# A change to a kernel

A Trainium2 kernel in raw Bass for eight cores. Each change is traced through the code before it is run; then its result is given, and at the end why.

## The inputs

From the reference program:

~~~python
D_MODEL = 2048
BATCH = 4
SEQ = 2048
DEPTH = 1
DEC_BATCH = 32
DEC_SEQ = 4
PAST_LEN = 8192
HEAD_DIM = 128
H_A = 8
H_B = 4
C_B = 128
H_M = 4
W_A = H_A * HEAD_DIM
W_B = H_B * C_B
W_M = H_M * HEAD_DIM
MIX_WIDTH = W_A + W_B + W_M
D_FF = 5632
DILATED = ((128, 1), (512, 4), (2048, 16))
WIN_MAX = 2048
BLK = 128
CHUNK = 128
N_MEM = 256
N_BUCKETS = 32
REL_MAX_DIST = WIN_MAX
EPS = 1e-6
SCALE = HEAD_DIM ** -0.5
IN_SPLITS = (W_A, 2 * W_A, 3 * W_A, 3 * W_A + W_B, 3 * W_A + 2 * W_B)
IN_WIDTH = 3 * W_A + 2 * W_B + W_M
def setup_inputs(seed: int = 0) -> dict:
    key = jax.random.key(seed)
    keys = iter(jax.random.split(key, 40))
    def nrm(shape, scale=1.0):
        return scale * jax.random.normal(next(keys), shape, jnp.float32)
    def gain(shape):
        return 1.0 + 0.05 * nrm(shape)
    w_buf = min(WIN_MAX, PAST_LEN)
    return {
        'x_prompt': nrm((BATCH, SEQ, D_MODEL)),
        'x_sample': nrm((DEC_BATCH, DEC_SEQ, D_MODEL)),
        'cache_win_k': nrm((DEPTH, DEC_BATCH, w_buf, H_A, HEAD_DIM)),
        'cache_win_v': nrm((DEPTH, DEC_BATCH, w_buf, H_A, HEAD_DIM)),
        'cache_mem_k': nrm((DEPTH, DEC_BATCH, N_MEM, H_M, HEAD_DIM)),
        'cache_mem_v': nrm((DEPTH, DEC_BATCH, N_MEM, H_M, HEAD_DIM)),
        'mem_prompt': nrm((BATCH, N_MEM, D_MODEL)),
        'rel_bias': nrm((N_BUCKETS, H_A), 0.5),
        'g_ffn1': gain((DEPTH, D_MODEL)),
        'w1_gate': nrm((DEPTH, D_MODEL, D_FF), D_MODEL ** -0.5),
        'w1_up': nrm((DEPTH, D_MODEL, D_FF), D_MODEL ** -0.5),
        'w1_down': nrm((DEPTH, D_FF, D_MODEL), D_FF ** -0.5),
        'g_mix': gain((DEPTH, D_MODEL)),
        'w_in': nrm((DEPTH, D_MODEL, IN_WIDTH), D_MODEL ** -0.5),
        'g_qa': gain((DEPTH, HEAD_DIM)),
        'g_ka': gain((DEPTH, HEAD_DIM)),
        'g_sgu': gain((DEPTH, H_B, C_B)),
        'w_sgu': nrm((DEPTH, H_B, CHUNK, CHUNK), CHUNK ** -0.5),
        'b_sgu': 1.0 + 0.1 * nrm((DEPTH, H_B, CHUNK)),
        'g_qm': gain((DEPTH, HEAD_DIM)),
        'g_mem': gain((DEPTH, D_MODEL)),
        'w_mem_kv': nrm((DEPTH, D_MODEL, 2 * W_M), D_MODEL ** -0.5),
        'g_km': gain((DEPTH, HEAD_DIM)),
        'g_mix_out': gain((DEPTH, MIX_WIDTH)),
        'w_out': nrm((DEPTH, MIX_WIDTH, D_MODEL), MIX_WIDTH ** -0.5),
        'g_ffn2': gain((DEPTH, D_MODEL)),
        'w2_gate': nrm((DEPTH, D_MODEL, D_FF), D_MODEL ** -0.5),
        'w2_up': nrm((DEPTH, D_MODEL, D_FF), D_MODEL ** -0.5),
        'w2_down': nrm((DEPTH, D_FF, D_MODEL), D_FF ** -0.5),
    }
~~~

## The kernel

This version passes the check below. Parts that the changes do not touch are left out, as marked.

~~~python
import contextlib
import numpy as np
import concourse.bass as bass
import concourse.mybir as mybir
from concourse.bass_utils import run_bass_kernel_spmd
F32 = mybir.dt.float32
BF16 = mybir.dt.bfloat16
AF = mybir.ActivationFunctionType
ALU = mybir.AluOpType
AX = mybir.AxisListType
NCORES = 8
D = 2048
# ... lines 13 to 15 left out
TP = 1024
TS = 16
T = TP + TS
# ... lines 19 to 38 left out
        self.off = off
# ... lines 40 to 55 left out
class Banks:
    def __init__(self):
        self.use = list(range(8))
        self.turn = 0
        self.n = 0
        self.count = {}
        self.holder = [None] * 8
        self.bank = {}
        self.full = {}
        self.freed = {}
    def take(self, label, by, b):
# ... lines 67 to 69 left out
        before = self.holder[b]
        self.count[by] = self.count.get(by, 0) + 1
# ... lines 72 to 75 left out
def item_parts(t):
    if t in (0, 1):
        q0, k0 = (0, 7) if t == 0 else (256, 9)
    elif t in (6, 7):
# ... lines 80 to 82 left out
    if t in (2, 3, 8, 9):
        out = []
        for i in range(2):
            r = (t % 2) * 2 + i
            half = 0 if t < 4 else 1
            for j, ct in enumerate((1, 2) if half == 0 else (3, 2)):
                out.append((i * 256 + j * 128, 128, ct * 512 + r, 4, half * 512 + r, 4))
        return out
    return [(i * 64, 64, (t - 4) * 8 + i, 16, (t - 4) * 8 + i, 16) for i in range(8)]
class Kernel:
    NW = 53000
    def __init__(self, nc, stack):
        self.nc = nc
        self.st = stack
        self.banks = Banks()
# ... lines 98 to 100 left out
    def declare(self):
        def din(name, shape):
            return self.nc.dram_tensor(name, list(shape), F32, kind="ExternalInput").ap()
        def dout(name, shape):
            return self.nc.dram_tensor(name, list(shape), F32, kind="ExternalOutput").ap()
        def dscr(name, shape, dt):
            return self.nc.dram_tensor(name, list(shape), dt).ap()
        self.xpT, self.xmT, self.memT = din("xpT", [NCH, 128, T]), din("xmT", [NCH, 128, TP]), din("memT", [NCH, 128, 256])
# ... lines 109 to 114 left out
        self.yT = dout("yT", [NCH, 128, T])
        self.o_wkT, self.o_wv = dout("o_wkT", [8, 128, TP]), dout("o_wv", [4, 8, 128, 256])
# ... lines 117 to 119 left out
        self.kvp_k, self.kvp_v = dscr("kvp_k", [8, 128, TP], BF16), dscr("kvp_v", [8, TP, 128], BF16)
        self.kvl_v = dscr("kvl_v", [8, TP, 128], BF16)
        self.mkv = dscr("mkv", [128, 2048], BF16)
        self.hscr = dscr("hscr", [NCH, 128, T], F32)
    def layout(self):
        nc, st = self.nc, self.st
        self.PS = [st.enter_context(nc.psum_tensor("ps%d" % i, [128, 512], F32))[:, :] for i in range(8)]
        self.arena = st.enter_context(nc.sbuf_tensor("arena", [128, self.NW], F32))
        def at(off):
            return Alloc(self.arena, off, self.NW)
        al = at(0)
# ... lines 131 to 134 left out
        self.RST = [al([T], F32) for _ in range(2)]
# ... lines 136 to 140 left out
        self.CATS = al([NCH, TS], BF16)
        wr_off = al.off
        self.WR = [al([NCH, 256], BF16) for _ in range(4)]
        at_wr = at(wr_off)
        self.WP = [at_wr([32, 128], BF16) for _ in range(4)]
        a_off = al.off
        self.RA = al([NCH, T], BF16)
        b_off = al.off
        self.RB = al([NCH, T], BF16)
        r_off = al.off
        self.R = al([NCH, T], F32)
        free_off = al.off
        self.ACTB, self.WD, spare = {}, {}, {}
        for p, off in (("P0", b_off), ("P1", a_off), ("P2", a_off)):
            al = at(off)
            self.ACTB[p] = al([8, T], BF16)
            self.WD[p] = [al([8, 128], BF16) for _ in range(4)]
            spare[p] = al.off
        self.XN = {"P0": self.RA, "P1": self.RB, "P2": self.RB}
        self.CAT = self.RA
        al = at(spare["P0"])
        self.memN = al([NCH, 256], BF16)
        assert al.off <= r_off
        al = at(free_off)
# ... lines 165 to 170 left out
        al = at(free_off)
        self.KS = al([8, TS], F32)
        self.vsa = al([1024], F32)
        kv_off = al.off
        self.Zp = [al([348], F32) for _ in range(6)]
        self.nb = [al([TP], BF16) for _ in range(2)]
        self.vb = [al([4, 256], BF16) for _ in range(2)]
        al = at(kv_off)
# ... lines 179 to 186 left out
        al = at(spare["P1"])
# ... lines 188 to 191 left out
        assert al.off <= b_off
        al = at(r_off)
        self.KT = al([8, 2 * TP], BF16)
        self.V1 = [al([9, 128], BF16) for _ in range(2)]
        self.V4 = [al([3, 4, 128], BF16) for _ in range(2)]
        self.V16 = [al([16, 128], BF16) for _ in range(2)]
        self.PB = [al([NPB], F32) for _ in range(2)]
# ... lines 199 to 210 stand in the diff
        self.mkT = al([4, 256], BF16)
        self.mvtok = al([2, 512], BF16)
        al = at(free_off)
        self.vf = [al([4, 256], F32) for _ in range(2)]
        self.vbf = [al([4, 256], BF16) for _ in range(2)]
        z_off = al.off
        al = at(free_off)
# ... lines 218 to 220 left out
        assert al.off <= z_off
        al = at(z_off)
        self.Z = [al([512], F32) for _ in range(6)]
        al = at(z_off)
        self.u = [al([TP], F32) for _ in range(2)]
        self.obf = [al([512], F32) for _ in range(2)]
        al = at(z_off)
        self.hb = [al([T], F32) for _ in range(2)]
    def semaphores(self):
        def sem(name):
            return self.st.enter_context(self.nc.semaphore(name))
        self.cst_in, self.const_set = sem("cst_in"), sem("const_set")
        self.psum_full = sem("psum_full")
        self.freed_by = {n: sem("freed_" + n) for n in ("act", "dve", "st", "sma", "smd")}
        self.act_freed, self.dve_freed, self.st_freed = self.freed_by["act"], self.freed_by["dve"], self.freed_by["st"]
        self.sma_freed, self.smd_freed = self.freed_by["sma"], self.freed_by["smd"]
# ... lines 237 to 255 left out
        self.mc_in, self.kt_in, self.kt2_in, self.mkv_in, self.wt_set = sem("mc_in"), sem("kt_in"), sem("kt2_in"), sem("mkv_in"), sem("wt_set")
        self.vbf_set = sem("vbf_set")
        self.vf_out, self.vbf_out = [sem("vf_out%d" % i) for i in range(2)], [sem("vbf_out%d" % i) for i in range(2)]
        self.zsq_set, self.rsv_set, self.vtok_set = sem("zsq_set"), sem("rsv_set"), sem("vtok_set")
        self.catb_set = sem("catb_set")
        self.zn_set, self.zn_out = sem("zn_set"), [sem("zn_out%d" % i) for i in range(6)]
# ... lines 262 to 265 left out
        self.catn_set, self.cats_set, self.catg_set = sem("catn_set"), sem("cats_set"), sem("catg_set")
# ... lines 267 to 286 left out
    def tables(self):
        self.plan = self.mix_plan()
        self.steps = {"P0": {}, "P1": {}, "P2": {}}
        m = self.steps["P0"]
        for j in range(8):
            m.setdefault(4 + j, []).append(("mx", j))
            m.setdefault(5 + j, []).append(("mst", j))
        m.setdefault(14, []).append(("mrs", 0))
        m.setdefault(15, []).append(("mrc", 0))
        for s in range(2):
            for j, name in enumerate(("mk", "mksq", "mkst", "mkrs", "mkn")):
                m.setdefault(17 + 5 * s + j, []).append((name, s))
            m.setdefault(28 + 2 * s, []).append(("mv", s))
        c = self.steps["P1"]
        unit, places = 0, []
        for g0, gn in FGROUPS:
            for _ in range(gn):
                unit += 2
                places.append(unit)
            for _ in range(8):
                unit += 1
                places.append(unit)
        self.n_places = len(places)
        def place(at):
            return min(i for i, v in enumerate(places) if v >= at)
        for s in range(10):
            c.setdefault(place(3 + 4 * s), []).append(("qp", s))
        k = place(3 + 4 * 9)
        for j, name in enumerate(("qz", "qsq", "qst", "qrs", "qn", "new", "newp", "newx", "newr")):
            c.setdefault(k + 1 + j, []).append((name, 0))
        first, last = unit // 2 - 8, unit - 24
        tile_at = [place(first + (last - first) * i // 84) for i in range(84)]
        for i in range(40):
            c.setdefault(tile_at[i], []).append(("kt", i))
            c.setdefault(tile_at[44 + i], []).append(("vt", i))
        for hf in range(2):
            c.setdefault(tile_at[19 + 20 * hf] + 1, []).append(("lg", hf))
            c.setdefault(tile_at[19 + 20 * hf] + 2, []).append(("lgx", hf))
        assert k + 5 < tile_at[0] and tile_at[39] + 2 < tile_at[44] and tile_at[83] + 1 < self.n_places - 8
        c.setdefault(tile_at[83] + 1, []).append(("fin", 0))
        self.tile_place = {}
        for pl, names in c.items():
# ... lines 329 to 337 left out
        def slab(key, src):
            self.slab_of[key] = len(self.slab_src)
            self.slab_src.append(src)
        for p, wgu in (("P0", self.w1gu), ("PK", None), ("P1", self.w1gu), ("X", None), ("O", None), ("P2", self.w2gu)):
            if p == "PK":
# ... lines 343 to 349 stand in the diff
                    slab((p, s), self.wout[s])
# ... lines 351 to 371 left out
    def pe(self, e):
        self.n_sq = 0
        self.n_sq_used = 0
        self.n_rstd = 0
# ... lines 376 to 378 left out
        self.sq_no, self.sq_free, self.rstd_no, self.rst_no = {}, {}, {}, {}
# ... lines 380 to 429 left out
    def free(self, e, before):
        if before is not None:
            by, count = before
            e.wait_ge(self.freed_by[by], count)
    def group(self, e, label, by, b=None):
        bank, before = self.banks.take(label, by, b)
        self.free(e, before)
        return self.PS[bank]
    def complete(self, m, label):
        m.then_inc(self.psum_full, 1)
        self.banks.n += 1
        self.banks.full[label] = self.banks.n
    def bank_of(self, label):
        return self.PS[self.banks.bank[label]]
# ... lines 444 to 456 left out
    def square_act(self, e, key, src, n):
        s = self.sq_no[key]
        if s >= 3:
            used, count = self.sq_free[s - 3]
            e.wait_ge(used, count)
# ... lines 462 to 467 left out
        for ti in range(len(tiles)):
# ... lines 469 to 504 left out
    def ffn_pe(self, e, p, tiles, norm, nxt, stat_banks):
# ... lines 506 to 511 left out
        for gi, (g0, gn) in enumerate(FGROUPS):
            for f, ti in self.units(p, gi, tiles):
# ... lines 514 to 520 left out
                for k in range(2):
                    label = (p, "gu"[k], f, ti)
# ... lines 523 to 545 left out
            for ds in range(8):
                for j in range(2):
                    d = self.wd_of[p, g0, ds * 2 + j]
                    e.wait_ge(self.wd_in[d % 4], 16 * (d // 4 + 1))
                    for ti, (t0, n) in enumerate(tiles):
                        if ds == 0 and j == 0:
                            e.wait_ge(self.dve_freed, self.banks.freed[p, "u", g0 + gn - 1, ti])
                        label = (p, "d", g0, ds * 2 + j, ti)
# ... lines 554 to 670 left out
        for ti, (t0, n) in enumerate(T3):
# ... lines 672 to 849 left out
        for ti, (t0, n) in enumerate(T2):
            self.rst_act(e, "n0", ti, t0, n)
    def rstd_act(self, e, label, n, used):
        k = self.rstd_no[label]
        r = self.rstd[k % 3][:, :n]
        if used is not None and k - self.rstd_base >= 3:
            e.wait_ge(used, k - self.rstd_base - 2)
        e.wait_ge(self.psum_full, self.banks.full[label])
        e.activation(out=r, in_=self.bank_of(label)[:, :n], func=AF.Ln, bias=self.epsc[:, 0:1], scale=1.0).then_inc(self.act_freed, 1)
        e.wait_ge(self.act_freed, self.banks.freed[label])
        e.activation(out=r, in_=r, func=AF.Exp, scale=-0.5).then_inc(self.rstd_set, 1)
    def prev_dve(self, e):
# ... lines 862 to 866 left out
        e.tensor_copy(out=self.XNS, in_=self.RA[:, :, TP:T]).then_inc(self.xns_set, 1)
# ... lines 868 to 907 left out
    def prev_sp(self, e):
        for j in range(8):
            e.wait_ge(self.sq_full, self.sq_no["n1P", 2 * j + 1, 2] + 1)
            e.dma_start(out=self.R[:, 2 * j:2 * j + 2, 0:TP], in_=self.xmT[2 * j:2 * j + 2].rearrange("c p t -> p c t")).then_inc(self.x_in[j], 16)
# ... lines 912 to 941 left out
    def smp_pe(self, e, name, i):
# ... lines 943 to 977 left out
        elif name == "kt":
# ... lines 979 to 983 left out
            K = self.tile[i % 6]
# ... lines 985 to 1054 left out
    def smp_dve(self, e, name, i):
        zq, zsr, qsh = self.zq, self.zsr[:TS, :], self.qsh
        g3 = lambda a: a.rearrange("p (g c) -> p g c", g=4)
        if name == "qz":
# ... lines 1059 to 1062 left out
            e.tensor_tensor(out=zq, in0=self.bank_of("qc")[:, 0:256].rearrange("p (a b) -> p a b", a=16),
                            in1=self.RST[1][:, TP:T].unsqueeze(1).to_broadcast([128, 16, TS]), op=ALU.mult).then_inc(self.smd_freed, 1)
# ... lines 1065 to 1107 left out
        elif name == "fin":
# ... lines 1109 to 1120 left out
            e.tensor_tensor(out=self.CATS[:, 0:8, :], in0=O[:, 0:128].rearrange("p (h q) -> p h q", h=8), in1=den[:, 0:8, :], op=ALU.mult)
            e.tensor_tensor(out=self.CATS[:, 12:16, :], in0=O[:, 128:192].rearrange("p (h q) -> p h q", h=4), in1=den[:, 8:12, :],
                            op=ALU.mult).then_inc(self.smd_freed, 1)
            e.tensor_copy(out=self.CATS[:, 8:12, :], in_=zq[:, 12:16, :]).then_inc(self.smd_freed, 1)
# ... lines 1125 to 1128 left out
    def mix_items(self):
        out = [("QM", h, ti) for h in range(4) for ti in range(2)]
        for h in range(8):
            out += [(kind, h, ti) for kind in ("K", "Q") for ti in range(2)]
        return out
    def item_slab(self, kind, h):
        return self.slab_of["X", {"QM": 16, "K": 4, "Q": 0}[kind] + h // 2]
    def mix_plan(self):
# ... lines 1137 to 1211 stand in the diff
            if kind in ("v", "w"):
                s, b = i // 8, i % 8
# ... lines 1214 to 1219 left out
                if kind == "w" and i == 0:
                    self.banks.use = [0, 1, 2]
# ... lines 1222 to 1228 left out
            elif kind == "rs":
# ... lines 1230 to 1234 left out
                self.banks.use = list(range(8))
# ... lines 1236 to 1247 left out
            elif kind == "mix":
                e.wait_ge(self.wt_set, 1)
                e.wait_ge(self.vtok_set, 2 * (i // 2 + 1))
                for ti in range(2):
                    ps = self.group(e, ("mix", i, ti), "dve")
# ... lines 1253 to 1255 left out
                    self.complete(m, ("mix", i, ti))
            elif kind == "z":
# ... lines 1258 to 1263 stand in the diff
                for ko in range(NCH):
                    m = e.matmul(ps, lhsT=self.WR[q % 4][:, ko, (h % 2) * 128:(h % 2) * 128 + 128], rhs=XN[:, ko, t0:t0 + n],
# ... lines 1266 to 1268 left out
            elif kind == "st":
                ps = self.group(e, ("sz", i), "act")
# ... lines 1271 to 1277 stand in the diff
                e.wait_ge(self.zn_set, i + 1)
                for mt in range(2):
                    ps = self.group(e, ("ms", i, mt), "act")
                    m = e.matmul(ps, lhsT=self.mkT[:, h, mt * 128:(mt + 1) * 128], rhs=self.CAT[:, 12 + h, ti * 512:ti * 512 + 512], start=True, stop=True)
                    self.complete(m, ("ms", i, mt))
            elif kind == "mo":
# ... lines 1284 to 1289 left out
                ps = self.group(e, ("mo", i), "dve")
                for mt in range(2):
                    m = e.matmul(ps, lhsT=self.mvtok[:, mt, h * 128:(h + 1) * 128], rhs=self.Pt[(2 * i + mt) % 4], start=(mt == 0), stop=(mt == 1))
                self.complete(m, ("mo", i))
            elif kind == "a":
                self.attn_pe(e, i)
            elif kind == "cs":
                c, ti = self.early_square(i)
                n = T3[ti][1]
                label, by, over = self.square_group(i)
                first, last = c in (0, 8, 12), c in (5, 11, 15)
                if first:
                    self.group(e, label, by, 3)
                m = self.square_pe(e, ("cat", c, ti), self.bank_of(label), n, over, first, last)
# ... lines 1304 to 1311 stand in the diff
        e.wait_ge(self.dve_freed, self.banks.freed["rsx"])
        self.rstd_base = 24
        for kind, i in self.plan:
            s, b = i // 8, i % 8
            if kind == "v":
# ... lines 1317 to 1319 left out
                    e.wait_ge(self.vbf_set, 4 * (u - 1))
                e.wait_ge(self.psum_full, self.banks.full["v", s, b])
# ... lines 1322 to 1327 stand in the diff
                e.activation(out=self.zsv[:, b, :], in_=self.bank_of(("w", s, b))[:, 0:256], func=AF.Identity,
                             scale=self.rsc[:, b:b + 1]).then_inc(self.act_freed, 1)
# ... lines 1330 to 1334 left out
                e.activation(out=ssv, in_=ssv, func=AF.Exp, scale=-0.5).then_inc(self.rsv_set, 1)
            elif kind == "z":
# ... lines 1337 to 1343 stand in the diff
                        e.wait_ge(self.vf_out[j], 64)
                        e.wait_ge(self.vbf_out[j], 128)
                if i >= 2:
                    e.wait_ge(self.psum_full, self.banks.full["mo", i - 2])
# ... lines 1348 to 1350 left out
            elif kind == "mo":
                r = self.rden[i % 2]
                if i >= 2:
                    e.wait_ge(self.dve_freed, self.banks.freed["mo", i - 2])
# ... lines 1355 to 1360 left out
            elif kind == "cq":
                c, ti = self.early_square(i)
                t0, n = T3[ti]
# ... lines 1364 to 1371 stand in the diff
            elif kind == "cn":
                label = ("cm", i) if i < 3 else ("cb", i - 3)
# ... lines 1374 to 1383 stand in the diff
                e.activation(out=r, in_=r, func=AF.Exp, scale=-0.5).then_inc(self.rstd_set, 1)
    def mix_dve(self, e):
        rst = self.RST[1]
# ... lines 1387 to 1393 stand in the diff
            s, b = i // 8, i % 8
# ... lines 1395 to 1400 left out
            elif kind == "w":
# ... lines 1402 to 1404 left out
                if i in (8, 12):
                    e.wait_ge(self.vtok_set, i // 4 - 1)
# ... lines 1407 to 1409 left out
            elif kind == "wn":
                b = i % 2 * 4
                e.wait_ge(self.rsv_set, 2 * i + 2)
                e.tensor_tensor(out=self.vtok[i // 2][:, b:b + 4].rearrange("p b (g c) -> p (b g) c", g=2),
                                in0=self.zsv[:, b:b + 4].rearrange("p b (g c) -> p (b g) c", g=2),
                                in1=self.ssv[:, 2 * b:2 * b + 8].unsqueeze(2).to_broadcast([128, 8, 128]), op=ALU.mult).then_inc(self.vtok_set, 1)
            elif kind == "u":
                g, ti = i // 2, i % 2
# ... lines 1418 to 1425 stand in the diff
                e.tensor_tensor(out=self.u[g % 2][:, t0:t0 + n], in0=self.bank_of(("U", g, ti)), in1=rst[:, t0:t0 + n], op=ALU.mult).then_inc(self.dve_freed, 1)
            elif kind == "mix":
                for ti, (t0, n) in enumerate(T2):
                    label = ("mix", i, ti)
                    e.wait_ge(self.psum_full, self.banks.full[label])
                    if i:
                        e.wait_ge(self.catb_set, 2 * i + ti - 1)
                    e.scalar_tensor_tensor(out=self.obf[ti].rearrange("p (j t) -> p j t", j=4), in0=self.bank_of(label).rearrange("p (j t) -> p j t", j=4),
                                           scalar=self.cst[:, C_GSGU + i:C_GSGU + i + 1],
                                           in1=self.bsgu[:, i * 128:(i + 1) * 128].unsqueeze(1).to_broadcast([128, 4, 128]),
# ... lines 1436 to 1447 stand in the diff
                e.wait_ge(self.psum_full, self.banks.full["z", i])
                e.tensor_tensor(out=self.Z[i % 6], in0=self.bank_of(("z", i)), in1=rst[:, T2[ti][0]:T2[ti][0] + 512], op=ALU.mult).then_inc(self.dve_freed, 1)
            elif kind == "zn":
                part, h, ti = items[i]
                t0 = T2[ti][0]
                k = self.rstd_no["sz", i]
                z, r = self.Z[i % 6], self.rstd[k % 3]
                e.wait_ge(self.rstd_set, k + 1)
                if part == "QM":
# ... lines 1457 to 1467 stand in the diff
            elif kind == "mo":
                h, ti = i // 2, i % 2
                e.wait_ge(self.rdm_set, i + 1)
                e.wait_ge(self.psum_full, self.banks.full["mo", i])
# ... lines 1472 to 1478 stand in the diff
                for c in range(12, 16) if i < 3 else range(8, 12):
                    x = e.scalar_tensor_tensor(out=self.CAT[:, c, t0:t0 + n], in0=self.CAT[:, c, t0:t0 + n], scalar=self.cst[:, C_G + 32 + c:C_G + 33 + c],
                                               in1=self.rstd[k % 3][:, :n], op0=ALU.mult, op1=ALU.mult)
                x.then_inc(self.catn_set, 1)
            elif kind == "cg":
                t0, n = T3[i]
                e.wait_ge(self.psum_full, self.banks.full["ca", i])
                e.tensor_copy(out=self.RST[0][:, t0:t0 + n], in_=self.bank_of(("ca", i))[:, :n]).then_inc(self.smd_freed, 1)
                for c in range(6):
                    x = e.tensor_scalar(out=self.CAT[:, c, t0:t0 + n], in0=self.CAT[:, c, t0:t0 + n], scalar1=self.cst[:, C_G + 32 + c:C_G + 33 + c],
                                        scalar2=None, op0=ALU.mult)
                x.then_inc(self.catg_set, 1)
    def mix_sp(self, e):
# ... lines 1492 to 1510 left out
        e.dma_start(out=self.KT[:, 0:6, 0:TP], in_=self.kvp_k[0:6].rearrange("h d t -> d h t")).then_inc(self.kt_in, 16)
        self.head_sp(e, 0)
        self.head_sp(e, 1)
        items = self.mix_items()
        for i, (kind, h, ti) in enumerate(items):
# ... lines 1516 to 1524 stand in the diff
    def head_sp(self, e, h):
        i = h % 2
        if h >= 2:
            used, count = self.pt_free[10 * (h - 2) + 9]
            e.wait_ge(used, count)
# ... lines 1530 to 1539 left out
    def attn_pe(self, e, t):
        if t == 0:
            self.banks.use = [0, 1, 2, 3]
            self.act_before = self.banks.count["act"]
# ... lines 1544 to 1546 left out
        if t < 83:
            if t < 80:
                h = t // 10
                if t % 10 == 0:
                    self.head_wait(e, h)
                    e.wait_ge(self.zn_set, 8 + 4 * (h + 1))
# ... lines 1553 to 1555 left out
                for c, n, k0, ks, q0, qs in item_parts(t % 10):
                    m = e.matmul(ps[:, c:c + n], lhsT=self.KT[:, h, k0:k0 + 127 * ks + 1:ks], rhs=self.CAT[:, h, q0:q0 + (n - 1) * qs + 1:qs],
                                 start=True, stop=True)
                self.complete(m, ("s", t))
            if t >= 3:
                b = t - 3
                h, it = b // 10, b % 10
                i, half = h % 2, 0 if it < 4 else 1
                pt = self.Pt[b % 4]
                if it == 0 or it == 4:
                    e.wait_ge(self.od_zero, 2 * h + half + 1)
                e.wait_ge(self.pt_set, b + 1)
                if it not in (4, 5):
                    O, Dn = self.PS[4 + half], self.PS[6 + half]
                    for c, n, k0, ks, q0, qs in item_parts(it):
# ... lines 1571 to 1575 left out
                    q0 = item_parts(it)[0][4] - half * 512
                    for j in range(2):
                        if it in (0, 1, 6, 7):
# ... lines 1579 to 1583 left out
                    if it == 9:
# ... lines 1585 to 1590 left out
                else:
                    r0 = (it - 4) * 8
                    for hf in range(2):
# ... lines 1594 to 1599 left out
                        if hf == 0 and it == 5:
# ... lines 1601 to 1604 left out
    def attn_dve(self, e, t):
        if t == 0:
# ... lines 1607 to 1609 left out
                e.memset(self.PS[6 + half][:, :], 0.0).then_inc(self.od_zero, 1)
# ... lines 1611 to 1617 stand in the diff
                if it == 0:
# ... lines 1619 to 1623 left out
                if it in (0, 1, 6, 7):
                    c = B_1A if it == 0 else B_1B
                    e.scalar_tensor_tensor(out=tm, in0=ps, scalar=SCALE, in1=pb[:, c:c + 512], op0=ALU.mult, op1=ALU.add).then_inc(self.dve_freed, 1)
                else:
# ... lines 1628 to 1634 stand in the diff
        e.wait_ge(self.den_set, 2 * h + half + 1)
        e.tensor_tensor(out=self.CAT[:, h, half * 512:half * 512 + 512], in0=self.PS[4 + half][:, :], in1=self.rden[half], op=ALU.mult).then_inc(self.half_set, 1)
# ... lines 1637 to 1640 left out
    def attn_act(self, e, t):
        if t < 84:
            if t < 80:
                e.wait_ge(self.dve_freed, self.banks.freed["s", t])
                if t >= 4:
                    used, count = self.pt_free[t - 4]
                    e.wait_ge(used, count)
                e.activation(out=self.Pt[t % 4], in_=self.tmp[t % 2], func=AF.Exp).then_inc(self.pt_set, 1)
            for half, lag in ((0, 9), (1, 13)):
                if t >= lag and (t - lag) % 10 == 0 and (t - lag) // 10 < 8:
                    self.half_act(e, (t - lag) // 10, half)
    def half_act(self, e, h, half):
        if h == 0:
            e.wait_ge(self.dve_freed, self.banks.freed["mo", 7])
# ... lines 1655 to 1660 left out
    def late_pe(self, e):
        for ti in range(3):
            label = ("cl", ti)
            self.group(e, label, "dve")
            for c in (6, 7):
# ... lines 1666 to 1687 stand in the diff
    def out_group(self, e, m, ti, part, chunks):
        t0, n = T3[ti]
        q = self.slab_of["O", m // 2]
        if m % 2 == 0 and ti == 0 and part == "ob":
            e.wait_ge(self.wr_in[q % 4], 16 * (q // 4 + 1))
        if m == 0 and part == "ob":
            e.wait_ge(self.catn_set, 3 + ti + 1)
        ps = self.group(e, (part, m, ti), "dve")
        for ko in chunks:
            mm = e.matmul(ps[:, :n], lhsT=self.WR[q % 4][:, ko, (m % 2) * 128:(m % 2) * 128 + 128], rhs=self.CAT[:, ko, t0:t0 + n],
                          start=(ko == chunks[0]), stop=(ko == chunks[-1]))
        self.complete(mm, (part, m, ti))
        self.slab_end[q] = self.banks.n
    def out_act(self, e):
        e.wait_ge(self.half_set, 16)
        for ti, (t0, n) in enumerate(T3):
            for c in (6, 7):
                self.square_act(e, ("cat", c, ti), self.CAT[:, c, t0:t0 + n], n)
        for ti, (t0, n) in enumerate(T3):
# ... lines 1707 to 1711 left out
        for m in range(16):
            for ti, (t0, n) in enumerate(T3):
                e.wait_ge(self.hr_set, 3 * m + ti + 1)
                self.xn_act(e, "n2", m, t0, n, ti)
# ... lines 1716 to 1723 stand in the diff
            for c in (6, 7):
# ... lines 1725 to 1735 stand in the diff
        t0, n = T3[ti]
        if ti == 0:
            e.wait_ge(self.h_in[m % 2], 16 * (m // 2 + 1))
        e.wait_ge(self.psum_full, self.banks.full["ob", m, ti])
        e.tensor_tensor(out=self.R[:, m, t0:t0 + n], in0=self.bank_of(("ob", m, ti))[:, :n], in1=self.hb[m % 2][:, t0:t0 + n],
                        op=ALU.add).then_inc(self.dve_freed, 1)
# ... lines 1742 to 1753 left out
    def out_sp(self, e):
# ... lines 1755 to 1760 stand in the diff
                e.wait_ge(self.dve_freed, self.banks.freed["ob", m - 2, 2])
# ... lines 1762 to 1780 left out
def make_in_maps(inputs):
# ... lines 1782 to 1785 left out
    def gl(v):
        return v.reshape(NCH, 128).T
# ... lines 1788 to 1802 left out
    cst[:, C_GSGU:C_GSGU + 4] = g_sgu.T
    cst[:, C_GMEM:C_GMEM + 16] = gl(f("g_mem")[0])
    for i, name in enumerate(("g_ffn1", "g_mix", "g_mix_out", "g_ffn2")):
# ... lines 1806 to 1808 left out
    for t in range(4):
        for dl, dil in enumerate((1, 4, 16)):
# ... lines 1811 to 1846 left out
        for half in range(2):
# ... lines 1848 to 1856 left out
    for c in range(NCORES):
        b, half = c // 2, c % 2
        ctile = np.empty((80, 128, 1024), np.float32)
        for s in range(4):
            n = 4 * c + s
            rows = [np.arange(1920, 2048)] + [1536 + 4 * key + t for t in range(4)] + [16 * key + t for t in range(4)]
            for j, r in enumerate(rows):
# ... lines 1864 to 1868 left out
        xpT = np.concatenate([xp[b, 0:TP], xs], axis=0).T.reshape(NCH, 128, T)
# ... lines 1870 to 1888 left out
        b, half = c // 2, c % 2
# ... lines 1890 to 1908 left out
~~~

## The check

Each version is built for the chip and then run in the instruction-level simulator with its race detector on. The run must end, and the outputs must be finite and agree with the reference within bounds. A version can fail by a data race, a semaphore race, a deadlock, NaN or inf, wrong values, a read of memory that it has not written, or a refusal by the build. The simulator fills memory that was never written with NaN and refuses most reads of bytes that still belong to an earlier tile.

## Change 1, to the kernel above

~~~diff
--- before.py
+++ after.py
@@ -199,12 +199,16 @@
         self.WT = al([4, 128], BF16)
         self.bsgu = al([512], F32)
         assert al.off <= free_off
-        al = at(r_off)
+        al = at(r_off + 6 * TP)
         self.zsv = al([8, 256], F32)
+        assert al.off <= r_off + 8 * TP
+        al = at(a_off + 4 * (T // 2))
         self.vtok = [al([8, 256], BF16) for _ in range(2)]
+        assert al.off <= a_off + 8 * (T // 2)
+        al = at(a_off + 11 * (T // 2))
         self.zsq = al([256], F32)
         self.ssv = al([16], F32)
-        assert al.off <= r_off + 5 * TP
+        assert al.off <= a_off + 12 * (T // 2)
         al = at(r_off + 6 * TP)
         self.mc = al([NMC - M_TRIU], F32)
         al = at(r_off + 7 * TP)
@@ -343,7 +347,7 @@
                 for s in range(8):
                     slab((p, s), self.win[4 + s])
             elif p == "X":
-                for s in (8, 9, 10, 11, 16, 17, 4, 0, 5, 1, 6, 2, 7, 3, 14, 15, 12, 13):
+                for s in (8, 9, 10, 11, 16, 17, 4, 0, 5, 1, 14, 15, 12, 13, 6, 2, 7, 3):
                     slab((p, s), self.win[s])
             elif p == "O":
                 for s in range(8):
@@ -1137,75 +1141,83 @@
         plan, done = [], 0
         def att(n):
             nonlocal done
-            for t in range(done, min(done + n, 84)):
+            for t in range(done, min(done + n, 85)):
                 plan.append(("a", t))
-            done = min(done + n, 84)
+            done = min(done + n, 85)
+        before, behind, squares = [], [], 0
+        def slot_squares(now):
+            nonlocal before, behind, squares
+            for name, k in behind:
+                plan.append((name, k))
+            behind = []
+            for k in before:
+                plan.append(("cs", k))
+                if k < 24 and k % 4 == 3:
+                    plan.append(("cn", k // 4))
+                    behind.append(("cv", k // 4))
+                if k >= 24 and k % 6 == 5:
+                    behind.append(("cg", (k - 24) // 6))
+            before = list(range(squares, min(42, squares + now)))
+            for k in before:
+                plan.append(("cq", k))
+            squares += len(before)
+        def z_slot(i):
+            plan.append(("z", i))
+            if i not in (24, 25) and i >= 2:
+                plan.append(("st", i - 2))
+            if i not in (24, 25, 26) and i >= 3:
+                plan.append(("zn", i - 3))
         for v in range(32):
             plan.append(("v", v))
             if v == 2:
                 plan.append(("rs", 0))
-        for i in range(40):
-            plan.append(("z", i))
-            if i >= 2:
-                plan.append(("st", i - 2))
-            if i >= 3:
-                plan.append(("zn", i - 3))
+        for i in range(24):
+            z_slot(i)
             if 5 <= i < 13:
                 plan.append(("ms", i - 5))
             if 6 <= i < 14:
                 plan.append(("mo", i - 6))
             if i >= 16:
                 att(3 if i % 2 == 0 else 2)
-        squares = 0
-        def behind(k):
-            plan.append(("cs", k))
-            if k < 12 and k % 4 == 3:
-                plan.append(("cn", k // 4))
-            if 12 <= k < 30 and k % 6 == 5:
-                plan.append(("cg", (k - 12) // 6))
-            if k >= 30 and k % 4 == 1:
-                plan.append(("cn", 3 + (k - 30) // 4))
-        before = []
-        def slot_squares(now):
-            nonlocal before, squares
-            for k in before:
-                behind(k)
-            before = list(range(squares, min(42, squares + now)))
-            for k in before:
-                plan.append(("cq", k))
-            squares += len(before)
         for v in range(24):
             plan.append(("w", v) if v < 16 else ("u", v - 16))
             if v < 2:
-                plan.append(("st", 38 + v))
+                plan.append(("st", 22 + v))
             if v < 3:
-                plan.append(("zn", 37 + v))
-            slot_squares(0 if v < 3 else 1 if v < 16 else 3 if v == 16 else 2)
+                plan.append(("zn", 21 + v))
+            slot_squares(1 if 3 <= v < 15 else 0)
             att(v % 2)
             if 5 <= v < 18 and v % 4 == 1:
                 plan.append(("wn", (v - 5) // 4))
             if v >= 19 and v % 2 == 1:
                 plan.append(("mix", (v - 19) // 2))
-        assert squares == 30
-        att(1)
-        plan.append(("mix", 3))
-        for k in range(8):
-            slot_squares(0 if k < 2 else 2)
+        for i in range(24, 40):
+            z_slot(i)
+            if i == 24:
+                plan.append(("mix", 3))
+            slot_squares(2 if 26 <= i < 32 else 0)
+            att(1 if i < 28 else 2 if i < 30 or i % 2 else 3)
+        for j in range(20):
+            if j < 2:
+                plan.append(("st", 38 + j))
+            if j < 3:
+                plan.append(("zn", 37 + j))
+            slot_squares(2 if j < 9 else 0)
             att(1)
-        slot_squares(0)
-        att(84)
+            if 4 <= j < 19:
+                plan.append(("ob", j - 4))
+        att(85)
         assert squares == 42
         return plan
     def early_square(self, k):
-        if k < 12:
-            return 12 + k % 4, k // 4
-        if k < 30:
-            return (k - 12) % 6, (k - 12) // 6
-        return 8 + (k - 30) % 4, (k - 30) // 4
+        if k < 24:
+            return (12 if k < 12 else 8) + k % 4, k % 12 // 4
+        return (k - 24) % 6, (k - 24) // 6
     def square_group(self, k):
         ti = self.early_square(k)[1]
-        return (("cm", ti), "sma", 512) if k < 12 else (("ca", ti), "smd", 1024) if k < 30 else (("cb", ti), "sma", 512)
+        return (("cm", ti), "sma", 512) if k < 12 else (("cb", ti), "sma", 512) if k < 24 else (("ca", ti), "smd", 1024)
     def mix_pe(self, e):
+        self.rstd_user = {}
         XN = self.RB
         items = self.mix_items()
         for kind, i in self.plan:
@@ -1258,6 +1270,8 @@
                 part, h, ti = items[i]
                 t0, n = T2[ti]
                 q = self.item_slab(part, h)
+                if i == 34:
+                    self.banks.use = [0, 1, 2, 3]
                 if ti == 0 and h % 2 == 0:
                     e.wait_ge(self.wr_in[q % 4], 16 * (q // 4 + 1))
                 ps = self.group(e, ("z", i), "dve")
@@ -1271,7 +1285,12 @@
                 m = self.square_pe(e, ("sz", i), ps, 512, 128, True, True)
                 self.complete(m, ("sz", i))
                 self.rstd_no["sz", i] = self.n_rstd
+                self.rstd_user[self.n_rstd] = (self.zn_set, i + 1)
                 self.n_rstd += 1
+            elif kind == "ob":
+                if i == 0:
+                    self.banks.use = [0, 1, 2]
+                self.out_group(e, i // 3, i % 3, "ob", range(8, 16))
             elif kind == "ms":
                 h, ti = i // 2, i % 2
                 e.wait_ge(self.mkv_in, 32)
@@ -1304,8 +1323,14 @@
                 if last:
                     self.complete(m, label)
                     if by == "sma":
+                        self.rstd_user[self.n_rstd] = (self.catn_set, ti + (1 if i < 12 else 4))
                         self.rstd_no[label] = self.n_rstd
                         self.n_rstd += 1
+    def rstd_free(self, e, label):
+        k = self.rstd_no[label] - 3
+        if k in self.rstd_user:
+            used, count = self.rstd_user[k]
+            e.wait_ge(used, count)
     def mix_act(self, e):
         e.wait_ge(self.ks_out, 32)
         e.wait_ge(self.smp_out, 16)
@@ -1322,6 +1347,9 @@
                 e.activation(out=self.vf[u % 2][:, b % 4, :], in_=self.bank_of(("v", s, b))[:, 0:256], func=AF.Identity,
                              scale=self.rsc[:, b:b + 1]).then_inc(self.act_freed, 1)
             elif kind == "w":
+                if i == 0:
+                    e.wait_ge(self.wt_set, 1)
+                    e.wait_ge(self.psum_full, self.banks.full["mo", 7])
                 if i in (8, 12):
                     e.wait_ge(self.vtok_set, i // 4 - 1)
                 e.wait_ge(self.psum_full, self.banks.full["w", s, b])
@@ -1337,7 +1365,8 @@
                 e.wait_ge(self.dve_freed, self.banks.freed["z", i])
                 self.square_act(e, ("sz", i), self.Z[i % 6], 512)
             elif kind == "st":
-                self.rstd_act(e, ("sz", i), 512, self.zn_set)
+                self.rstd_free(e, ("sz", i))
+                self.rstd_act(e, ("sz", i), 512, None)
             elif kind == "ms":
                 if i == 0:
                     for j in range(2):
@@ -1364,8 +1393,9 @@
                 if i == 0:
                     e.wait_ge(self.dve_freed, self.banks.freed["mo", 7])
                     e.wait_ge(self.cats_set, 1)
-                if i == 30:
+                if i == 12:
                     e.wait_ge(self.catb_set, 8)
+                    e.wait_ge(self.cats_set, 2)
                 if c < 6:
                     e.wait_ge(self.half_set, 2 * c + 2)
                 self.square_act(e, ("cat", c, ti), self.CAT[:, c, t0:t0 + n], n)
@@ -1374,10 +1404,7 @@
                 k = self.rstd_no[label]
                 n = T3[i % 3][1]
                 r = self.rstd[k % 3][:, :n]
-                if i == 0:
-                    e.wait_ge(self.zn_set, 40)
-                if i >= 3:
-                    e.wait_ge(self.catn_set, i - 2)
+                self.rstd_free(e, label)
                 e.wait_ge(self.psum_full, self.banks.full[label])
                 e.activation(out=r, in_=self.bank_of(label)[:, :n], func=AF.Ln, bias=self.epsc[:, 0:1], scale=1.0).then_inc(self.sma_freed, 1)
                 e.wait_ge(self.sma_freed, self.banks.freed[label])
@@ -1387,7 +1414,7 @@
         items = self.mix_items()
         k_outs = {}
         e.wait_ge(self.smp_out, 16)
-        e.tensor_copy(out=self.CAT[:, :, TP:T], in_=self.CATS).then_inc(self.cats_set, 1)
+        e.tensor_copy(out=self.CAT[:, 12:16, TP:T], in_=self.CATS[:, 12:16, :]).then_inc(self.cats_set, 1)
         e.wait_ge(self.psum_full, self.banks.full["rsx"])
         e.tensor_copy(out=self.rsc[:, 0:8], in_=self.bank_of("rsx")[:, 0:8]).then_inc(self.dve_freed, 1)
         for kind, i in self.plan:
@@ -1418,8 +1445,8 @@
                 t0, n = T2[ti]
                 if i == 0:
                     for j in range(6):
-                        e.wait_ge(self.zn_out[j], 16 * sum(1 for k, it in enumerate(items) if it[0] == "K" and k % 6 == j))
-                    e.wait_ge(self.zn_set, 40)
+                        e.wait_ge(self.zn_out[j], 16 * sum(1 for k, it in enumerate(items[:24]) if it[0] == "K" and k % 6 == j))
+                    e.wait_ge(self.zn_set, 24)
                 if g >= 2 and ti == 0:
                     e.wait_ge(self.catb_set, 2 * (g - 1))
                 e.wait_ge(self.psum_full, self.banks.full["U", g, ti])
@@ -1436,12 +1463,16 @@
                                            op0=ALU.mult, op1=ALU.add).then_inc(self.dve_freed, 1)
                     e.wait_ge(self.dve_freed, self.banks.freed[label])
                     e.tensor_tensor(out=self.CAT[:, 8 + i, t0:t0 + n], in0=self.obf[ti], in1=self.u[i % 2][:, t0:t0 + n], op=ALU.mult).then_inc(self.catb_set, 1)
+                if i == 3:
+                    e.tensor_copy(out=self.CAT[:, 0:12, TP:T], in_=self.CATS[:, 0:12, :]).then_inc(self.cats_set, 1)
             elif kind == "z":
                 part, h, ti = items[i]
                 if i == 6:
                     e.wait_ge(self.mc_in, 32)
                     e.tensor_tensor(out=self.WT, in0=self.mc[:, M_WSGU - M_TRIU:].rearrange("p (g t) -> p g t", g=4),
                                     in1=self.mc[:, 0:128].unsqueeze(1).to_broadcast([128, 4, 128]), op=ALU.mult).then_inc(self.wt_set, 1)
+                if i == 24:
+                    e.wait_ge(self.catb_set, 8)
                 if i >= 6 and items[i - 6][0] == "K":
                     k_outs[i % 6] = k_outs.get(i % 6, 0) + 16
                     e.wait_ge(self.zn_out[i % 6], k_outs[i % 6])
@@ -1457,11 +1488,15 @@
                     e.scalar_tensor_tensor(out=self.CAT[:, 12 + h, t0:t0 + 512], in0=z, scalar=self.cst[:, C_GQM:C_GQM + 1], in1=r,
                                            op0=ALU.mult, op1=ALU.mult).then_inc(self.zn_set, 1)
                 elif part == "Q":
+                    if h == 4:
+                        e.wait_ge(self.psum_full, self.banks.full["mix", 3, 1])
                     e.scalar_tensor_tensor(out=self.CAT[:, h, t0:t0 + 512], in0=z, scalar=self.cst[:, C_GQA:C_GQA + 1], in1=r,
                                            op0=ALU.mult, op1=ALU.mult).then_inc(self.zn_set, 1)
                 else:
                     if h == 0 and ti == 0:
                         e.wait_ge(self.h_out, 16 * NCH)
+                    if h == 6 and ti == 0:
+                        e.wait_ge(self.vtok_set, 4)
                     e.scalar_tensor_tensor(out=self.KT[:, h, TP + t0:TP + t0 + 512], in0=z, scalar=self.cst[:, C_GKA:C_GKA + 1], in1=r,
                                            op0=ALU.mult, op1=ALU.mult)
                     e.scalar_tensor_tensor(out=z, in0=z, scalar=self.cst[:, C_GKA:C_GKA + 1], in1=r, op0=ALU.mult, op1=ALU.mult).then_inc(self.zn_set, 1)
@@ -1472,7 +1507,9 @@
                 e.tensor_tensor(out=self.CAT[:, 12 + h, ti * 512:ti * 512 + 512], in0=self.bank_of(("mo", i)), in1=self.rden[i % 2], op=ALU.mult).then_inc(self.dve_freed, 1)
             elif kind == "a":
                 self.attn_dve(e, i)
-            elif kind == "cn":
+            elif kind == "ob":
+                self.out_b_dve(e, i // 3, i % 3)
+            elif kind == "cv":
                 t0, n = T3[i % 3]
                 k = self.rstd_no["cm" if i < 3 else "cb", i % 3]
                 e.wait_ge(self.rstd_set, k + 1)
@@ -1516,9 +1553,8 @@
             if kind == "K":
                 e.wait_ge(self.zn_set, i + 1)
                 e.dma_start(out=self.o_wkT[h, :, ti * 512:ti * 512 + 512], in_=self.Z[i % 6]).then_inc(self.zn_out[i % 6], 16)
-            if (kind, h, ti) == ("Q", 0, 1):
-                e.wait_ge(self.psum_full, self.banks.full["mo", 7])
-                e.wait_ge(self.wt_set, 1)
+            if (kind, h, ti) == ("Q", 3, 1):
+                e.wait_ge(self.vtok_set, 4)
                 e.dma_start(out=self.KT[:, 6:8, 0:TP], in_=self.kvp_k[6:8].rearrange("h d t -> d h t")).then_inc(self.kt2_in, 16)
             if kind == "K" and ti == 1 and h >= 2:
                 self.head_sp(e, h)
@@ -1611,7 +1647,7 @@
             for j in range(2):
                 e.wait_ge(self.vf_out[j], 64)
                 e.wait_ge(self.vbf_out[j], 128)
-        if t < 84:
+        if t < 85:
             if t < 80:
                 h, it = t // 10, t % 10
                 pb = self.PB[h % 2]
@@ -1628,7 +1664,7 @@
                     r, c, n = (8, B_16, 64) if it in (4, 5) else (2, B_4A if it < 4 else B_4B, 256)
                     e.scalar_tensor_tensor(out=tm.rearrange("p (r c) -> p r c", r=r), in0=ps.rearrange("p (r c) -> p r c", r=r), scalar=SCALE,
                                            in1=pb[:, c:c + n].unsqueeze(1).to_broadcast([128, r, n]), op0=ALU.mult, op1=ALU.add).then_inc(self.dve_freed, 1)
-            for half, lag in ((0, 9), (1, 13)):
+            for half, lag in ((0, 10), (1, 14)):
                 if t >= lag and (t - lag) % 10 == 0 and (t - lag) // 10 < 8:
                     self.half_dve(e, (t - lag) // 10, half)
     def half_dve(self, e, h, half):
@@ -1666,22 +1702,17 @@
                 m = self.square_pe(e, ("cat", c, ti), self.bank_of(label), T3[ti][1], 1024, c == 6, c == 7)
             self.complete(m, label)
     def out_pe(self, e):
-        self.banks.use = [0, 1, 2]
-        for ti in range(3):
-            self.out_group(e, 0, ti, "ob", range(8, 16))
         e.wait_ge(self.half_set, 16)
         for b in range(4, 8):
             self.banks.holder[b] = None
         self.norm_begin_pe(e, "n2", T3, [5, 6, 7])
         self.banks.use = [0, 1, 2, 3, 4]
         self.late_pe(e)
-        for ti in range(3):
-            self.out_group(e, 1, ti, "ob", range(8, 16))
         for m in range(16):
             for ti in range(3):
                 if m == 0 and ti == 0:
                     e.wait_ge(self.catg_set, 6)
-                if m >= 2:
+                if m >= 5:
                     self.out_group(e, m, ti, "ob", range(8, 16))
                 self.out_group(e, m, ti, "oa", range(0, 8))
                 self.norm_behind_pe(e, "n2", T3, m, ti, 3)
@@ -1716,8 +1747,6 @@
         for ti, (t0, n) in enumerate(T3):
             self.rst_act(e, "n2", ti, t0, n)
     def out_dve(self, e):
-        for ti in range(3):
-            self.out_b_dve(e, 0, ti)
         for ti, (t0, n) in enumerate(T3):
             e.wait_ge(self.psum_full, self.banks.full["cl", ti])
             e.tensor_tensor(out=self.RST[0][:, t0:t0 + n], in0=self.bank_of(("cl", ti))[:, :n], in1=self.RST[0][:, t0:t0 + n], op=ALU.add).then_inc(self.dve_freed, 1)
@@ -1725,11 +1754,9 @@
                 x = e.tensor_scalar(out=self.CAT[:, c, t0:t0 + n], in0=self.CAT[:, c, t0:t0 + n], scalar1=self.cst[:, C_G + 32 + c:C_G + 33 + c],
                                     scalar2=None, op0=ALU.mult)
             x.then_inc(self.catg_set, 1)
-        for ti in range(3):
-            self.out_b_dve(e, 1, ti)
         for m in range(16):
             for ti in range(3):
-                if m >= 2:
+                if m >= 5:
                     self.out_b_dve(e, m, ti)
                 self.out_a_dve(e, m, ti)
     def out_b_dve(self, e, m, ti):
@@ -1755,6 +1782,7 @@
         for k in range(6):
             outs = sum(1 for i, it in enumerate(self.mix_items()) if it[0] == "K" and i % 6 == k)
             e.wait_ge(self.zn_out[k], 16 * outs)
+        e.wait_ge(self.zn_set, 40)
         e.wait_ge(self.catb_set, 8)
         for m in range(16):
             if m >= 2:
~~~

### Trace

1. Diff inventory, in order.
 - Layout: `zsv` moves to `r_off + 6 * TP` (KT heads 6 and 7). `vtok` moves into CAT chunks 4 to 7, and `zsq` and `ssv` into CAT chunk 11.
 - Slabs: the "X" order puts 14, 15, 12, 13 ahead of 6, 2, 7, 3.
 - Plan: attention has 85 steps. z 24 to 39 move behind the w/u stage, mix 3 stands in slot 24, and 15 `ob` groups and new squares are scheduled.
 - PE: bank lists change at z 34 and at ob 0, and `rstd_user` is recorded.
 - ACT: `rstd_free` replaces several waits, and there are new waits at w 0 and square 12.
 - DVE: the CATS copy is split, there are new waits at u 0, z 24, Q 4 and K 6, and `ob` and `cv` are new kinds.
 - SP: the KT heads 6 and 7 load moves to ("Q", 3, 1) and waits `vtok_set` 4.
 - attn_dve: lags become 10 and 14.
 - out_pe, out_dve, out_sp: the first 5 m values of `ob` go early, and `zn_set` 40 is awaited.

2. Layout sums, in fp32 words.
 - `zsv` is 8*256 = 2048, which equals 2*TP, so its assert holds.
 - `vtok` is 2*1024 = 2048 against 4*520 = 2080.
 - `zsq` plus `ssv` is 256 + 16 = 272 against 520. The asserts close these, unless the hidden Alloc pads.

3. Does `zsv` overwrite `mc` or the mkT/mvtok neighbours while they are read? ACT at w 0 waits `wt_set` 1 (the read of `mc` is done) and the completion of ("mo", 7), the last matmul on mvtok. In the other direction, K 6 waits `vtok_set` 4 before writing KT 6, and the SP load of KT heads 6 and 7 waits the same. Four `wn`, each with one increment, make 4, and each increment comes from the instruction that reads `zsv`. Closed.

4. Is `vtok` in CAT 4 to 7 overwritten early? The initial copy is now `CAT[:, 12:16, TP:T]` only. Q of heads 0 to 3 (z up to 23) writes chunks 0 to 3. Q 4 waits for ("mix", 3, 1), and the copy to chunks 0 to 12 stands after mix 3 on DVE, whose own waits cover both mix 3 banks. `zsq` and `ssv` in chunk 11 are finished before mix 3 writes it, because mix 3 on PE waits `vtok_set` 4. Closed.

5. Attention count. Slots 16 to 23 give 3+2 four times: 20, t 0 to 19. The w/u loop adds one on each odd v: 12, t 20 to 31. Slots 24 to 27 add 4, slots 28 and 29 add 4, and slots 30 to 39 add 25, reaching t 64. The 20 j slots reach t 84. The last half is `half_dve(7, 1)` at 70 + 14 = 84, inside `t < 85`. PE at t 84 meets neither printed score branch nor a block beyond b = 79; the lines at 1544 to 1546 are left out. Head 4 starts at t 40 in slot 30 and needs `zn_set` 28; zn 27 is in that same slot, ahead of it. Head 7 (t 70, j 5) needs 40, reached at j 2. Consistent.

6. Square count. w slots 3 to 14 give 12, slots 26 to 31 give 12, and j 0 to 8 give 18: 42. `assert squares == 42` holds.

7. SP before the moved wait. K items 20 and 21 are sent before ("Q", 3, 1), which is item 23. So u 0, which now counts K items among `items[:24]`, needs only DMAs issued ahead of that wait. head_sp(2) needs block 9, done on PE at t 12, and head_sp(3) stands after item 21's DMA. No circle arises here.

8. The new DVE wait at z 24. The lines are `if i == 24: e.wait_ge(self.catb_set, 8)`, placed before the write of `self.Z[i % 6]`. Z shares z_off with `u` and `obf`, so the wait is meant to hold Z[0] until the last mix has read them. Who brings `catb_set` to 8?
 - The increment is `e.tensor_tensor(out=self.CAT[:, 8 + i, t0:t0 + n], ...).then_inc(self.catb_set, 1)`, once for each of the two ti in a mix, on DVE.
 - Mix 0 is planned at v 19, mix 1 at v 21, mix 2 at v 23. By the end of that loop the value is 6.
 - A count of two per mix agrees with the u waits: g 2 at v 20 waits 2, g 3 at v 22 waits 4. It also agrees with mix i's own wait of `2 * i + ti - 1`, which for mix 3, ti 0 is 5.

9. Where is mix 3 in the plan? The loop body is `z_slot(i)`, then `if i == 24: plan.append(("mix", 3))`. `z_slot(24)` appends ("z", 24) only, since st and zn are excluded for 24. The order is thus mix 2 (v 23), att, z 24, mix 3. `mix_dve` walks `for kind, i in self.plan:` on one queue, and the Trainium skill states that the VectorE queue is strict FIFO. DVE therefore stops at z 24 waiting for 8 with the semaphore at 6, and the two missing increments are in mix 3, behind the wait on the same queue.

10. Can another engine supply them? The printed users of `catb_set` elsewhere are waits only: ACT at square 12 (8), SP in `out_sp` (8), and the DVE u and mix waits. A total of 8 over four mixes also fits `out_sp`, which is satisfied by 8 with nothing else counting. PE goes on past z 24 and computes ("mix", 3, 0) into a bank, but its result is drained only by the DVE that is stopped. No path raises the semaphore.

11. Remaining places. In slots j 1 to 4 the bank list is [0, 1, 2, 3] while ("ca", 0) is opened in bank 3, and score groups rotate over that list. A score group landing on bank 3 would wait for a drain that comes later. `Banks.take` is left out, so this stays undecided, and it would be met after z 24. `rstd_free` keys each slot by the user three numbers back, both for zn and for cv, and is coherent. The early `ob` groups reach m 4, ti 2 at j 18, matching `m >= 5`.

12. Forecast: data placement and most orderings hold, but the DVE wait at z 24 asks for increments that only the following plan entry on the same queue makes. This happens on every schedule, before the suspect bank use in step 11. DVE stops, PE then blocks on unfreed banks, and the kernel can never end.

Verdict before the run: it deadlocks (chance of passing: 3 in 100).

### Result

The version deadlocked.

~~~text
DeadlockException: Deadlock detected!
simulate(): machine quiescent with 5 timeline(s) still parked — deadlock:
  Core 0: DVE waits for an instruction of its own.
  Core 0: DVE is stuck at I-32106 (EventSemaphore, just before kernel.py:1480): catb_set (Sem191) is 6 and must be >= 8. DVE I-32113 (TensorTensor, kernel.py:1465) would add 1, but comes 7 instructions after this wait, on the same engine; 1 more instruction would add to it.
  Core 0: SP is stuck at I-35657 (EventSemaphore, just before kernel.py:1555): zn_set (Sem192) is 24 and must be >= 25. DVE I-32144 (TensorScalarPtr, kernel.py:1502) would add 1, but comes 38 instructions after I-32106, where DVE is stuck; 15 more instructions would add to it.
  Core 0: PL is stuck at I-35117 (EventSemaphore, just before kernel.py:644): psum_full (Sem102) is 1223 and must be >= 1239. PE I-16801 (Matmult, kernel.py:1593) would add 1, but comes 4 instructions after I-16797, where PE is stuck; 749 more instructions would add to it.
  Core 0: PE is stuck at I-16797 (EventSemaphore, just before kernel.py:1593): freed_dve (Sem104) is 1060 and must be >= 1061. DVE I-32108 (TensorTensor, kernel.py:1480) would add 1, but comes 2 instructions after I-32106, where DVE is stuck; 716 more instructions would add to it.
  Core 0: ACT is stuck at I-27842 (EventSemaphore, just before kernel.py:466): freed_dve (Sem104) is 1060 and must be >= 1061. DVE I-32108 (TensorTensor, kernel.py:1480) would add 1, but comes 2 instructions after I-32106, where DVE is stuck; 716 more instructions would add to it.
~~~

## Trying a fix

Steps 8 to 10 name the reported fault: DVE stops at z 24 with `catb_set` 6 of 8, and the TensorTensor 7 instructions later belongs to mix 3; the other four parked engines follow. Step 11's suspicion is mended too: a 66 to a 69 run over four banks while bank 3 likely awaits `cg`.

~~~diff
--- before.py
+++ after.py
@@ -1193,7 +1193,7 @@
                 plan.append(("mix", (v - 19) // 2))
         for i in range(24, 40):
-            z_slot(i)
             if i == 24:
                 plan.append(("mix", 3))
+            z_slot(i)
             slot_squares(2 if 26 <= i < 32 else 0)
             att(1 if i < 28 else 2 if i < 30 or i % 2 else 3)
@@ -1289,6 +1289,4 @@
                 self.n_rstd += 1
             elif kind == "ob":
-                if i == 0:
-                    self.banks.use = [0, 1, 2]
                 self.out_group(e, i // 3, i % 3, "ob", range(8, 16))
             elif kind == "ms":
@@ -1319,4 +1317,6 @@
                 first, last = c in (0, 8, 12), c in (5, 11, 15)
                 if first:
+                    if i == 24:
+                        self.banks.use = [0, 1, 2]
                     self.group(e, label, by, 3)
                 m = self.square_pe(e, ("cat", c, ti), self.bank_of(label), n, over, first, last)
~~~

Mix 3 now precedes z 24 on DVE, so its two increments bring `catb_set` to 8 before the wait, which still guards Z against `u` and `obf`. Bank 3 leaves the rotation when square 24 opens ("ca", 0), so no score waits for the later `cg`. The bank counts follow from PE order, and plan order keeps each drain ahead of reuse. The left-out `Banks.take` and an ordering hidden behind the first deadlock remain the risks. Chance of passing: 80 in 100.

The patched version deadlocked.

~~~text
DeadlockException: Deadlock detected!
simulate(): machine quiescent with 5 timeline(s) still parked — deadlock:
  Core 0: ACT waits for PE, PE waits for ACT.
  Core 0: ACT is stuck at I-27860 (EventSemaphore, just before kernel.py:466): psum_full (Sem102) is 1231 and must be >= 1232. PE I-16893 (Matmult, kernel.py:453) would add 1, but comes 2 instructions after I-16891, where PE is stuck; 741 more instructions would add to it.
  Core 0: PE is stuck at I-16891 (EventSemaphore, just before kernel.py:453): freed_act (Sem103) is 120 and must be >= 121. ACT I-27864 (Activation, kernel.py:862) would add 1, but comes 4 instructions after I-27860, where ACT is stuck; 15 more instructions would add to it.
[cut]
~~~

### A second try, on top of the first

The first fault is gone; a second one that it hid shows. The message is cut, but its lead pair is whole. Instruction distances put ACT at z 26, waiting in `square_act` for `psum_full` 1232; its st 24 `Ln`, 4 instructions later, would free the bank. Square numbers likely follow consumption on PE: st 25, cs 12, cs 13, st 26, so z 26 waits for st 25. Groups st 24, a 34, z 27, st 25 put st 25 on st 24's bank. The change's `slot_squares(2 if 26 <= i < 32 else 0)` mixes a one-slot lag with st's two-slot lag, while ACT produces z 26 before squares 12 and 13. A repair needs equal lags and one square a slot: two would still make the next z wait for st two slots on.

~~~diff
--- before.py
+++ after.py
@@ -1145,5 +1145,5 @@
                 plan.append(("a", t))
             done = min(done + n, 85)
-        before, behind, squares = [], [], 0
+        before, behind, squares = [[]], [], 0
         def slot_squares(now):
             nonlocal before, behind, squares
@@ -1151,5 +1151,5 @@
                 plan.append((name, k))
             behind = []
-            for k in before:
+            for k in before.pop(0):
                 plan.append(("cs", k))
                 if k < 24 and k % 4 == 3:
@@ -1158,8 +1158,8 @@
                 if k >= 24 and k % 6 == 5:
                     behind.append(("cg", (k - 24) // 6))
-            before = list(range(squares, min(42, squares + now)))
-            for k in before:
+            before.append(list(range(squares, min(42, squares + now))))
+            for k in before[-1]:
                 plan.append(("cq", k))
-            squares += len(before)
+            squares += len(before[-1])
         def z_slot(i):
             plan.append(("z", i))
@@ -1192,10 +1192,12 @@
             if v >= 19 and v % 2 == 1:
                 plan.append(("mix", (v - 19) // 2))
+        before.insert(0, [])
         for i in range(24, 40):
             if i == 24:
                 plan.append(("mix", 3))
             z_slot(i)
-            slot_squares(2 if 26 <= i < 32 else 0)
+            slot_squares(1 if i < 36 else 0)
             att(1 if i < 28 else 2 if i < 30 or i % 2 else 3)
+        before.pop(0)
         for j in range(20):
             if j < 2:
@@ -1271,5 +1273,5 @@
                 t0, n = T2[ti]
                 q = self.item_slab(part, h)
-                if i == 34:
+                if i == 38:
                     self.banks.use = [0, 1, 2, 3]
                 if ti == 0 and h % 2 == 0:
~~~

ACT now produces z n, then its square, and PE consumes both two slots later in that order, so the numbers agree. Slots 24 to 35 give 12 squares, keeping the total at 42. Square 23 is consumed in slot 37, hence four banks only from z 38. Every `rstd_free` user, recounted, stands in an earlier slot. The risks are left-out square and bank code, or a race in the early `ob` groups that no run has reached. Chance of passing: 77 in 100.

The patched version passed the check.

The run passed and DVE, ACT and PE got past both stalls; the patched version was not run on a chip. It cures both faults. It gives up two squares a slot in slots 26 to 31 and the four banks for z 34 to 37 and from square 24 to ob 0. No run tested the bank hunks alone.

The second cause guesses at left-out numbering. "A repair needs equal lags" is too strong: ACT has to square in the order in which PE consumes.

## Why change 1 failed

Two rules decide the case. A wait that needs an increment planned later on its own in-order queue can never be met; the Trainium skill's page on hangs names unsatisfiable semaphore waits as a cause. A ring of three squares needs the producer's order to match the consumer's, and no square may wait for a consumption that itself needs the producer's next steps.

Before the change, both held. Every z stood ahead of the w and u entries, so no z followed a mix, and u 0 waited for `zn_set` 40. The first `cq` came at v 3, after st 38 and st 39, so no z square was left to mix with them. Moving z 24 to 39 behind the w and u stage removed both protections.

The wait for `catb_set` 8 stays, with mix 3 ahead of it. ACT now makes the z squares and squares 12 to 23 in the order in which PE consumes them, which is likely the order of their numbers. A chip would hang on both faults too (not run).

The trace in hindsight. The trace's forecast was right for the first deadlock, and steps 8 and 9 decided it. It missed the second: step 6 counts the squares, but no step compares the order in which ACT makes them with the order in which PE consumes them. The first try's forecast missed it too: "plan order keeps each drain ahead of reuse" follows the banks and leaves out the ring of squares.

Step 1 is false in listing "new waits at u 0": those waits existed, and the diff only lowers `zn_set` 40 to 24 and the K count to `items[:24]`. Its "new squares" are the same 42 squares as before, in another order. Step 4 is false in "chunks 0 to 12": `0:12` is chunks 0 to 11. Step 9 is false in its order "mix 2 (v 23), att, z 24": `att(v % 2)` is appended before the mix of its slot, so the order is att, mix 2, z 24, mix 3. The cause is not affected.

Step 5 rested partly on left-out lines.

Step 11's bank 3 doubt rested on the left-out `Banks.take`. The first try removed the overlap before any run reached it, so the runs neither confirm nor refute it. The patched version takes bank 3 out of the list when square 24 opens its group.

To carry over. When a change reorders a plan that one engine's queue follows, count the increments planned ahead of each new or moved wait. If the missing ones are made later on that same queue, it hangs on every schedule. Where two streams share a small ring, check also that the producer fills it in the order in which the consumer empties it, and that it never waits for a slot whose emptying needs the producer's own later steps.
